# A change to a kernel

A Trainium2 kernel in raw Bass. Each change is traced through the code before it is run; then its result is given, and at the end why.

## The inputs

From the reference program:

~~~python
D_MODEL = 1024
BATCH = 1
SEQ = 1024
DEPTH = 2
DEC_BATCH = 8
DEC_SEQ = 8
PAST_LEN = 512
PAGE_SIZE = 128
N_MIXERS = 2
N_GDN = (DEPTH + 1) // 2
N_NSA = DEPTH // 2
GDN_HEADS = 8
GDN_DK = 128
GDN_DV = 128
GDN_CONV = 4
GDN_CHUNK = 64
GDN_QKV = GDN_HEADS * (2 * GDN_DK + GDN_DV)
GDN_IN = GDN_QKV + GDN_HEADS * GDN_DV + 2 * GDN_HEADS
NSA_HEADS = 16
NSA_KV_GROUPS = 2
NSA_HPG = NSA_HEADS // NSA_KV_GROUPS
NSA_DH = 64
NSA_KV_DIM = NSA_KV_GROUPS * NSA_DH
CMP_LEN = 32
CMP_STRIDE = 16
CMP_HID = 256
SEL_BLOCK = 64
SEL_TOP = 16
WINDOW = 512
Q_BLOCK = 128
NSA_IN = NSA_HEADS * NSA_DH + 6 * NSA_KV_DIM + 3 * NSA_HEADS
D_FF = ((-(-8 * D_MODEL // 3) + 255) // 256) * 256
RMS_EPS = 1e-6
L2_EPS = 1e-6
NEG_BIG = -1e30
kernel_name = 'hybrid_gdn_nsa_decoder_step'
~~~

The reference program's inputs, by name, type and shape:

~~~text
x_prompt: float32 [1, 1024, 1024]
x_sample: float32 [8, 8, 1024]
cache_nsa_kv: float32 [1, 40, 128, 4, 2, 64]
cache_nsa_win: float32 [1, 8, 512, 2, 2, 64]
state_gdn: float32 [1, 8, 8, 128, 128]
state_gdn_conv: float32 [1, 8, 3, 3072]
page_table: int32 [8, 4]
norm1_w: float32 [2, 1024]
norm2_w: float32 [2, 1024]
final_norm_w: float32 [1024]
gdn_w_in: float32 [1, 1024, 4112]
gdn_conv_w: float32 [1, 4, 3072]
gdn_A_log: float32 [1, 8]
gdn_dt_bias: float32 [1, 8]
gdn_norm_w: float32 [1, 128]
gdn_w_out: float32 [1, 1024, 1024]
nsa_w_in: float32 [1, 1024, 1840]
nsa_pe_k: float32 [1, 32, 64]
nsa_pe_v: float32 [1, 32, 64]
nsa_cmp_w1_k: float32 [1, 2048, 256]
nsa_cmp_w2_k: float32 [1, 256, 64]
nsa_cmp_w1_v: float32 [1, 2048, 256]
nsa_cmp_w2_v: float32 [1, 256, 64]
nsa_w_out: float32 [1, 1024, 1024]
ffn_w_in: float32 [2, 1024, 5632]
ffn_w_out: float32 [2, 2816, 1024]
~~~

## The kernel

This version passes the check below. Parts that the changes do not touch are left out, as marked.

~~~python
from contextlib import ExitStack
import numpy as np
import concourse.bass as bass
from concourse import mybir
F32 = mybir.dt.float32
I32 = mybir.dt.int32
ALU = mybir.AluOpType
ACT = mybir.ActivationFunctionType
AX = mybir.AxisListType
ds = bass.ds
P = 128
D = 1024
KD = D // P
TP = 1024
NB, TS = 8, 8
NS = NB * TS
NT = TP + NS
HG = 8
# ... lines 19 to 24 left out
DH = 64
NPG = 4
NPHYS = 40
NCMP = 63
# ... lines 29 to 32 left out
CONST = {}
def const_table():
    cols = []
    def add(name, a):
        a = np.asarray(a, np.float32)
        full = np.zeros((P, a.shape[1]), np.float32)
        full[:a.shape[0]] = a
        CONST[name] = (sum(c.shape[1] for c in cols), a.shape[1])
# ... lines 41 to 48 left out
    same = (i8 // TS) == (j8 // TS)
# ... lines 50 to 76 left out
def open_core(nc, ctx, io):
# ... lines 78 to 82 left out
    def sb(name, cols):
        return ctx.enter_context(nc.sbuf_tensor(name, [P, cols], F32))
    c.ct = sb("consts", NCONST)
    c.xT = sb("xT", KD * NT)[:, :].rearrange("p (k t) -> p k t", k=KD)
    c.xn = sb("xn", KD * NT)[:, :].rearrange("p (k t) -> p k t", k=KD)
    c.xTf = c.xT.rearrange("p k t -> p (k t)")
    c.xnf = c.xn.rearrange("p k t -> p (k t)")
    c.normw = sb("normw", P)[:, :]
    c.convw = sb("convw", 96)[:, :]
    c.W = 32900
# ... lines 93 to 98 left out
    c.ps = ctx.enter_context(nc.psum_tensor("ps", [P, 4096], F32))
# ... lines 100 to 103 left out
def const(c, name):
    o, w = CONST[name]
    return c.ct[:, o:o + w]
def take(c, cols):
    a = c.work[:, c.at:c.at + cols]
    c.at += cols
    assert c.at <= c.W, c.at
    return a
def bank(c, b, n=1):
    return c.ps[:, 512 * b:512 * (b + n)]
# ... lines 114 to 124 left out
def sems(nc, ctx, c, *names):
    c.n += 1
    new = [nc.alloc_semaphore(f"{n}_{c.n}") for n in names]
    c.open_sems += new
    return new
# ... lines 130 to 137 left out
    rows = take(c, 9 * D).rearrange("p (t d) -> p t d", t=9)
# ... lines 139 to 141 left out
        ld, ldc, tr, ev, zero, cpy = sems(nc, ctx, c, "loaded", "consts_loaded", "turned", "evacuated", "zeroed", "zero2")
# ... lines 143 to 157 left out
            def _(pool):
                pool.memset(vec[:, :], 0.0).then_inc(zero, 1)
# ... lines 160 to 164 left out
            def _(pe):
                pe.wait_ge(ldc, 16)
                pe.wait_ge(ld, 9 * 16)
                for n, (src, dst) in enumerate(jobs):
                    if n >= 8:
                        pe.wait_ge(ev, n - 7)
                    r = src.shape[0]
                    pe.transpose(bank(c, n % 8)[:, 0:r], src, const(c, "ident")[0:r, 0:r]).then_inc(tr, 1)
            @block.vector
            def _(dve):
                for n, (src, dst) in enumerate(jobs):
                    dve.wait_ge(tr, n + 1)
                    w = dst.shape[1]
                    dve.tensor_copy(dst, bank(c, n % 8)[:, 0:w]).then_inc(ev, 1)
# ... lines 179 to 185 left out
        acc = proj_psum(c, 0)
# ... lines 187 to 197 left out
            def _(pe):
                for k in range(KD):
                    pe.wait_ge(sqr, k + 1)
                    for n, ((o, w), a) in enumerate(zip(CH, acc)):
                        mm = pe.matmul(a, const(c, "ones"), sq[:, k % 2, o:o + w], start=(k == 0), stop=(k == KD - 1))
                    mm.then_inc(ss, 1)
            @block.vector
            def _(dve):
                dve.wait_ge(root, 3)
                dve.reciprocal(rt[:, :], rt[:, :]).then_inc(inv, 1)
                dve.wait_ge(inv, 1)
                for k in range(KD):
                    dve.scalar_tensor_tensor(out=out[:, k, :], in0=c.xT[:, k, :], scalar=c.normw[:, which * 8 + k:which * 8 + k + 1],
                                             in1=rt[:, :], op0=ALU.mult, op1=ALU.mult).then_inc(done, 1)
# ... lines 212 to 242 left out
def out_stage(c, nk, src, rhs, wbuf, wl, issued, p, after=None, back=None):
# ... lines 244 to 247 left out
        mm0, mm1, free0, free1, last, upd, sqd, added, summed, root, inv, done = sems(
            nc, ctx, c, "tile0_done", "tile1_done", "tile0_taken", "tile1_taken", "last_tile_chunk", "last_rows_updated", "rows_squared",
            "squares_added", "squares_summed", "rooted", "inverted", "normed")
# ... lines 251 to 330 left out
HK = KD // 2
HT = NT // 2
SUB = HT // 2
# ... lines 334 to 383 left out
        mixed, wmix, wstep, mm, av, dv, pv = sems(
            nc, ctx, c, "tokens_mixed", "weights_mixed", "weights_chain", "product_done", "scalar_done", "vector_done", "hidden_multiplied")
# ... lines 386 to 545 left out
    rows = take(c, 2 * P)
# ... lines 547 to 565 left out
            def _(pool):
                pool.memset(ba, 0.0).then_inc(z, 1)
                pool.memset(gs, 0.0).then_inc(z, 1)
                pool.memset(tot, 0.0).then_inc(z, 1)
# ... lines 570 to 638 left out
CONV_STEP = 2
# ... lines 640 to 655 left out
E_Q, E_K, E_V = [[(3 * j + m + 1) * UNIT for m in range(3)] for j in range(3)]
# ... lines 657 to 681 left out
        self.X, self.Y, self.Z = [512 * b for b in banks]
# ... lines 683 to 707 left out
    A, B, Dp, E0, E1, S = g0.X, g0.Y, g0.Z, g1.X, g1.Y, g1.Z
# ... lines 709 to 716 left out
    def ps(base, g, k, height=None, width=None):
        width = width or g.r
        return c.ps[0:(height or g.r), base + k * width:base + (k + 1) * width]
    def cols(a, g, height=None):
# ... lines 721 to 723 left out
    def psg(base, g, width=None):
# ... lines 725 to 736 left out
        (made, taken, hist, conv, sil, sqd, rooted, nconv, kq, vz, vt) = sems(
            nc, ctx, c, "unit_projected", "unit_taken", "history_set", "conv_done", "activated", "squared",
            "root_ready", "conv_rows_kept", "key_query_ready", "gate_ready", "values_ready")
        (p1, a1, egr, e2d, e2r, ltr, xrd, p2, zfree, scaled) = sems(
            nc, ctx, c, "turned_products", "tail_keys", "decays_from_start", "differences", "decays", "l_ready", "x_begun",
            "query_key", "scores_kept", "keys_scaled")
        pr, psr, yr, xr, mlr = [sems(nc, ctx, c, *[f"{n}_group{g}" for g in range(2)]) for n in
                                ("p_product", "p_copied", "y_products", "x_updated", "l_masked")]
# ... lines 745 to 750 left out
        (oc, osq, oss, ort, yd, dc, pc, first_step) = sems(
            nc, ctx, c, "o_copied", "o_squared", "o_summed", "o_rooted", "y_done", "vector_chain", "params_copied", "first_conv_chain")
# ... lines 753 to 847 left out
                            pe.transpose(ps(g.Z, g, k, width=P), blk(kT, g, k, P), const(c, "ident"))
# ... lines 849 to 851 left out
                            mm = pe.transpose(ps(g.X, g, k, width=P), blk(vT, g, k, P), const(c, "ident"))
# ... lines 853 to 920 left out
                    pe.transpose(ps(gs.Z, gs, 0, width=P), blk(kT, gs, 0, P), const(c, "ident"))
                    pe.transpose(ps(gs.Y, gs, 0, width=P), blk(vT, gs, 0, P), const(c, "ident")).then_inc(s1, 1)
# ... lines 923 to 1151 left out
                    def settle(ins):
                        n_chain[0] += 1
                        ins.then_inc(dc, 1)
                        dve.wait_ge(dc, i * CHAIN + n_chain[0])
# ... lines 1156 to 1177 left out
                        settle(dve.tensor_tensor(grp(xt, g), mask("ident", g), grp(xt, g), ALU.subtract))
# ... lines 1179 to 1217 left out
                            settle(dve.tensor_tensor(blk(xt, gs, 0), const(c, "ident")[0:NS, 0:NS], blk(xt, gs, 0), ALU.subtract))
# ... lines 1219 to 1342 left out
        back, tr, ev, st_, ow0, ow1 = sems(nc, ctx, c, "residual_back", "turned", "evacuated", "conv_stored", "out_w0_loaded", "out_w1_loaded")
        with nc.Block() as block:
            @block.sync
            def _(sp):
                sp.dma_start(wo[0], w_out[:, :, 0:P]).then_inc(ow0, 16)
                sp.dma_start(wo[1], w_out[:, :, P:2 * P]).then_inc(ow1, 16)
                sp.dma_start(c.xTf, park).then_inc(back, 16)
                sp.wait_ge(ev, 24)
                sp.dma_start(io["out8"][0, 0], conv_rows[0:3, :]).then_inc(st_, 16)
                sp.dma_start(io["out9"][0].rearrange("b r f -> (b r) f"), conv_rows[3:27, :]).then_inc(st_, 16)
            @block.tensor
            def _(pe):
                for n in range(24):
                    if n >= 8:
                        pe.wait_ge(ev, n - 7)
                    pe.transpose(bank(c, n % 8)[0:27, 0:P], c.newconv[:, n * 27:(n + 1) * 27], const(c, "ident")).then_inc(tr, 1)
            @block.vector
            def _(dve):
                for n in range(24):
                    dve.wait_ge(tr, n + 1)
                    dve.tensor_copy(conv_rows[0:27, n * P:(n + 1) * P], bank(c, n % 8)[0:27, 0:P]).then_inc(ev, 1)
# ... lines 1364 to 1370 left out
def final_stage(c, before):
    nc, io = c.nc, c.io
    c.at = 0
    rows = take(c, 9 * D).rearrange("p (t d) -> p t d", t=9)
    jobs = [(t, k) for t in range(9) for k in range(KD)]
    with ExitStack() as ctx:
        tr, ev, st_, normed, summed, root, inv = sems(nc, ctx, c, "turned", "evacuated", "rows_stored", "normed", "squares_summed", "rooted",
# ... lines 1378 to 1392 left out
            def _(dve):
                normalise(c, dve, before, 1, inv, 1, normed)
                dve.wait_ge(root, 1)
                normalise(c, dve, before, 2, inv, 2, normed)
            @block.scalar
            def _(act):
                act.wait_ge(summed, 1)
                root_of(c, act, before, 2, 6).then_inc(root, 1)
                for n, (t, k) in enumerate(jobs):
                    act.wait_ge(tr, n + 1)
                    r = P if t < 8 else NS
                    act.activation(rows[0:r, t, k * P:(k + 1) * P], bank(c, n % 8)[0:r, 0:P], ACT.Copy).then_inc(ev, 1)
# ... lines 1405 to 1418 left out
    a.qTf = take(c, HG * NT)
    a.qT = a.qTf.rearrange("p (k t) -> p k t", k=HG)
    a.kvT = take(c, 6 * NT).rearrange("p (k t) -> p k t", k=6)
    a.rows = take(c, 9 * 6 * P).rearrange("p (t f) -> p t f", t=9)
    a.gates = take(c, 9 * 48).rearrange("p (t f) -> p t f", t=9)
    a.kc = take(c, 320)
    a.vcp = take(c, P)
# ... lines 1426 to 1449 left out
def nsa_project(c, a, pre, before):
# ... lines 1451 to 1456 left out
    NQ, NK = HG // 2, 3
# ... lines 1458 to 1494 left out
            def _(act):
                act.wait_ge(summed, 1)
                root_of(c, act, before, 2, 6).then_inc(root, 1)
# ... lines 1498 to 1517 left out
    with ExitStack() as ctx:
        gm, gd, tr, ev, gst, vn, st = sems(nc, ctx, c, "gates_multiplied", "gates_done", "turned", "evacuated",
# ... lines 1520 to 1559 left out
            def _(act):
                act.wait_ge(gm, 1)
                act.activation(a.gates[:, 0:8, :], bank(c, 0)[:, 0:384].rearrange("p (t f) -> p t f", t=8), ACT.Sigmoid).then_inc(gd, 1)
                act.activation(a.gates[0:NS, 8, :], bank(c, 0)[0:NS, 384:432], ACT.Sigmoid).then_inc(gd, 1)
            @block.vector
            def _(dve):
                for n, (t, k) in enumerate(jobs):
                    dve.wait_ge(tr, n + 1)
                    r = P if t < 8 else NS
                    dve.tensor_copy(a.rows[0:r, t, k * P:(k + 1) * P], bank(c, 1 + n % 7)[0:r, 0:P]).then_inc(ev, 1)
def compress_stage(c, a):
# ... lines 1571 to 1573 left out
    NW = NPAIR // 8
# ... lines 1575 to 1580 left out
    bias = take(c, 4)
# ... lines 1582 to 1588 left out
    with ExitStack() as ctx:
        wl = sems(nc, ctx, c, *[f"w1_piece{q}_loaded" for q in range(PIECES)])
        pgl = sems(nc, ctx, c, *[f"pages{q}_loaded" for q in range(4)])
        pgs = sems(nc, ctx, c, *[f"pool_pages{q}_loaded" for q in range(4)])
        w2l, pel, tr, kept, pm, bc, hd, om, od = sems(
            nc, ctx, c, "w2_loaded", "positions_loaded", "turned", "pairs_kept", "piece_multiplied", "bias_copied",
            "hidden_done", "out_product", "out_copied")
        with nc.Block() as block:
            def fetch_pages(eng, kind, mine, landed):
                for q in range(4):
                    if kind:
                        eng.wait_ge(tr, 5 + 2 * q)
                    for n in mine:
                        hf, slot = n % 2, 4 * q + n // 2
                        page = eng.value_load(c.pages[0:1, q * 8 + n:q * 8 + n + 1], min_val=0, max_val=NPHYS - 1)
                        eng.dma_start(ring[hf * 64:hf * 64 + 64, slot], pool_d[ds(page, 1), kind].rearrange("o t q f -> (o t) q f")).then_inc(
# ... lines 1605 to 1621 left out
            def _(pool):
                fetch_pages(pool, 0, (0, 1), pgs)
                fetch_pages(pool, 1, (0, 1), pgs)
            @block.tensor
            def _(pe):
                def pairs(kind):
                    pe.wait_ge(pel, 32)
                    for n in range(JOBS):
                        if n >= 4:
                            pe.wait_ge(kept, kind * JOBS + n - 3)
                        b = bank(c, 4 + n % 4)
                        if n < 2:
                            for q in range(2):
                                mm = pe.matmul(b[q * DH:(q + 1) * DH, :], const(c, "ident")[:, n * DH:(n + 1) * DH], a.kvT[:, kind, q:TP:2],
                                               start=True, stop=True)
                        elif n == 2:
                            mm = pe.transpose(b[:, 0:LJ], pos[:, kind, :], const(c, "ident")[0:LJ, 0:LJ])
                        else:
# ... lines 1640 to 1642 left out
                            for s in range(4):
                                for par in range(2):
                                    mm = pe.matmul(b[par * DH:(par + 1) * DH, s * P:(s + 1) * P],
                                                   ring[:, 4 * q + s, par, g * DH:(g + 1) * DH], const(c, "ident"), start=True, stop=True)
                        mm.then_inc(tr, 1)
                def hidden(kind):
                    pe.wait_ge(kept, (kind + 1) * JOBS)
# ... lines 1650 to 1665 left out
                pe.wait_ge(kept, 2 * JOBS)
                for g in range(2):
                    for hf in range(2):
                        mm = pe.matmul(bank(c, 4)[g * DH:(g + 1) * DH, 0:NW], w2[:, 0, hf, :], hid[:, g * 2 + hf, :],
                                       start=(hf == 0), stop=(hf == 1))
                mm.then_inc(om, 1)
                hidden(1)
                pe.wait_ge(hd, 2)
                pe.wait_ge(od, 1)
# ... lines 1675 to 1682 stand in the diff
            def _(dve):
                def phases(g, first, n):
                    return xp[:, g, :, first // NPH:(first + n) // NPH].rearrange("p h m -> p m h")
                def keep_pairs(kind):
                    if kind:
                        dve.wait_ge(pm, PIECES)
                    for n in range(JOBS):
                        dve.wait_ge(tr, kind * JOBS + n + 1)
                        b = bank(c, 4 + n % 4)
                        if n < 2:
                            dve.tensor_copy(phases(n, 0, 512), b.rearrange("p (m h) -> p m h", h=NPH)).then_inc(kept, 1)
                        elif n == 2:
                            dve.tensor_copy(phases(0, NPAIR, LJ), b[:, 0:LJ].rearrange("p (m h) -> p m h", h=NPH))
                            dve.tensor_copy(phases(1, NPAIR, LJ), b[:, 0:LJ].rearrange("p (m h) -> p m h", h=NPH)).then_inc(kept, 1)
                        else:
                            q, g = (n - 3) // 2, (n - 3) % 2
                            dve.tensor_copy(phases(g, 512 * (q + 1), 512), b.rearrange("p (m h) -> p m h", h=NPH)).then_inc(kept, 1)
                def keep_bias(kind):
                    dve.wait_ge(pm, PIECES * (kind + 1))
                    if kind:
                        dve.wait_ge(hd, 1)
# ... lines 1704 to 1709 stand in the diff
                dve.wait_ge(om, 1)
# ... lines 1711 to 1717 stand in the diff
            @block.scalar
            def _(act):
                fetch_pages(act, 0, (2, 3, 4), pgl)
                fetch_pages(act, 1, (2, 3, 4), pgl)
                for kind in range(2):
                    act.wait_ge(bc, kind + 1)
                    if kind:
                        act.wait_ge(om, 1)
                    for n in range(4):
                        ins = act.activation(hid[:, n, :], bank(c, n)[:, 0:NW], ACT.Silu, bias=bias[:, n:n + 1])
                    ins.then_inc(hd, 1)
# ... lines 1729 to 1932 stand in the diff
    spare = a.rows.rearrange("p t f -> p (t f)")
    ring = [spare[:, n * 1024:(n + 1) * 1024].rearrange("p (n f) -> p n f", n=NPG) for n in range(6)]
    kv, wn = ring[0:3], ring[3:6]
    c.at = a.free
    kT = take(c, 2 * PAST)
    qb, knew, kcb, vcb, vnb = [[take(c, n) for _ in range(2)] for n in (NS, 2 * TS, 32, P, 2 * P)]
    pts = [take(c, 512) for _ in range(3)]
    small = [take(c, 12) for _ in range(2)]
    nmax, rsum, rc, coef = [[t[:, 3 * n:3 * n + 3] for t in small] for n in range(4)]
    ob = [take(c, P) for _ in range(2)]
    dead = a.kvT[:, 0:2, :].rearrange("p k t -> p (k t)")
    NPB = 2 * SK + NCMPS
    pb = [dead[:, n * NPB:(n + 1) * NPB] for n in range(2)]
# ... lines 1946 to 1952 left out
    with ExitStack() as ctx:
        kl = sems(nc, ctx, c, *[f"pages{n}_loaded" for n in range(3)])
        wl = sems(nc, ctx, c, *[f"window{n}_loaded" for n in range(3)])
        kt_, ktc, qc, sc, mk, mx, ex, cf, tr, ev, ev2, pv, cb, ot, od, vc = sems(
            nc, ctx, c, "keys_turned", "keys_copied", "inputs_copied", "scores_done", "masked", "maxima_ready", "probs_ready", "coefficients",
            "probs_turned", "turned_kept", "last_turned_kept", "outputs_done", "combined", "out_turned", "out_kept", "combine_chain")
        with nc.Block() as block:
            @block.gpsimd
            def _(pool):
                for b in range(NB):
                    if b >= 3:
                        pool.wait_ge(pv, b - 2)
                    for n in range(NPG):
                        page = pool.value_load(c.pages[0:1, b * NPG + n:b * NPG + n + 1], min_val=0, max_val=NPHYS - 1)
                        pool.dma_start(kv[b % 3][:, n, :], pool_d[ds(page, 1), :, 256:512].rearrange("o p f -> p (o f)")).then_inc(kl[b % 3], 16)
            @block.sync
            def _(sp):
                for b in range(NB):
                    if b >= 3:
                        sp.wait_ge(pv, b - 2)
                    sp.dma_start(wn[b % 3], win_d[b]).then_inc(wl[b % 3], 16)
            @block.tensor
            def _(pe):
# ... lines 1976 to 1985 left out
                def scores(b):
                    q, kn, kc = qb[b % 2], knew[b % 2], kcb[b % 2]
                    if b:
                        pe.wait_ge(ex, b)
                    pe.wait_ge(ktc, b + 1)
                    pe.wait_ge(qc, b + 1)
# ... lines 1992 to 2001 left out
                    mm.then_inc(sc, 1)
                def turn(b, x):
                    for m, (kind, n, col, w) in enumerate(GR[x]):
                        mm = pe.transpose(bank(c, 5 + x % 2)[0:w, m * P:(m + 1) * P], pb[b % 2][:, col:col + w], const(c, "ident"))
                    mm.then_inc(tr, 1)
                def products(b, x):
                    for m, (kind, n, col, w) in enumerate(GR[x]):
                        br = "csw".index(kind)
# ... lines 2010 to 2056 left out
            def _(dve):
# ... lines 2058 to 2067 left out
                def maxima(b):
                    dve.wait_ge(sc, b + 1)
                    for o, m in ((S0 + PAST, "s_new_add"), (WNEW, "s_new_add"), (W0, "s_far_add")):
                        dve.tensor_tensor(c.ps[:, o:o + TS], c.ps[:, o:o + TS], const(c, m), ALU.add).then_inc(mk, 1)
                    dve.wait_ge(mk, 3 * b + 3)
                    for br, (o, _, n) in enumerate(RANGE):
                        dve.tensor_reduce(nmax[b % 2][:, br:br + 1], c.ps[:, o:o + n], AX.X, ALU.max, negate=True).then_inc(mx, 1)
                def keep(b, x):
# ... lines 2076 to 2080 left out
                    while lo < len(ws):
# ... lines 2082 to 2084 left out
                        ins = dve.tensor_copy(pts[x][0:ws[lo], lo * P:hi * P], bank(c, 5 + x % 2)[0:ws[lo], lo * P:hi * P])
                        lo = hi
                    ins.then_inc(ev, 1)
                def coefficients(b):
                    n = b % 2
                    dve.wait_ge(ex, b + 1)
                    dve.reciprocal(rc[n], rsum[n]).then_inc(cf, 1)
                    dve.wait_ge(cf, 2 * b + 1)
                    dve.tensor_tensor(coef[n], rc[n], a.sgates[:, b * 3:b * 3 + 3], ALU.mult).then_inc(cf, 1)
                def combine(b):
                    n = b % 2
                    o = ob[n]
                    acc = bank(c, 7)
# ... lines 2098 to 2110 left out
                def keep_output(b):
                    dve.wait_ge(ot, b + 1)
                    xo = c.xn[:, :, b * TS + TP:b * TS + TP + TS]
                    dve.tensor_copy(xo[0:DH], bank(c, 6)[0:DH, 0:NS].rearrange("p (h t) -> p h t", h=HG))
                    dve.tensor_copy(xo[DH:P], bank(c, 6)[DH:P, NS:P].rearrange("p (h t) -> p h t", h=HG)).then_inc(od, 1)
# ... lines 2116 to 2130 left out
            def _(act):
# ... lines 2132 to 2136 left out
                def exps(b):
# ... lines 2138 to 2142 left out
                    for br, (o, d, w) in enumerate(RANGE):
                        ins = act.activation(pb[n][:, d:d + w], c.ps[:, o:o + w], ACT.Exp, bias=nmax[n][:, br:br + 1],
                                             accum_out=rsum[n][:, br:br + 1])
                    ins.then_inc(ex, 1)
                def keep_last(b):
# ... lines 2148 to 2150 left out
                    for m, (_, _, _, w) in enumerate(GR[2]):
                        ins = act.activation(pts[2][0:w, m * P:(m + 1) * P], bank(c, 5)[0:w, m * P:(m + 1) * P], ACT.Copy)
# ... lines 2153 to 2161 left out
def nsa_layer(c, pre, before):
# ... lines 2163 to 2171 left out
    def src(m, j):
# ... lines 2173 to 2215 left out
~~~

## The check

Each version is built for the chip and then run in the instruction-level simulator with its race detector on. The run must end, and the outputs must be finite and agree with the reference within bounds. A version can fail by a data race, a semaphore race, a deadlock, NaN or inf, wrong values, a read of memory that it has not written, or a refusal by the build. The simulator fills memory that was never written with NaN and refuses most reads of bytes that still belong to an earlier tile.

## Change 1, to the kernel above

~~~diff
--- before.py
+++ after.py
@@ -1675,8 +1675,9 @@
                 for n in range(9):
                     m, o = (NCMP, 0) if n == 0 else (NCMPS, 64 + 32 * (n - 1))
                     for g in range(2):
+                        r = slice(g * DH, g * DH + m) if n == 0 else slice(0, m)
                         for hf in range(2):
-                            mm = pe.matmul(bank(c, 4 + n // 4)[0:m, (n % 4) * P + g * DH:(n % 4) * P + (g + 1) * DH],
+                            mm = pe.matmul(bank(c, 4 + n // 4)[r, (n % 4) * P + g * DH:(n % 4) * P + (g + 1) * DH],
                                            hid[:, g * 2 + hf, o:o + m], w2[:, 1, hf, :], start=(hf == 0), stop=(hf == 1))
                 mm.then_inc(om, 1)
             @block.vector
@@ -1704,6 +1705,7 @@
                     for n in range(4):
                         ins = dve.tensor_copy(bias[:, n:n + 1], bank(c, n)[:, NW:NW + 1])
                     ins.then_inc(bc, 1)
+                dve.memset(a.vcp, 0.0)
                 keep_pairs(0)
                 keep_bias(0)
                 keep_pairs(1)
@@ -1711,7 +1713,8 @@
                 dve.tensor_copy(a.kc, bank(c, 4)[:, 0:NW]).then_inc(od, 1)
                 keep_bias(1)
                 dve.wait_ge(om, 2)
-                dve.tensor_copy(a.vcp[0:NCMP, :], bank(c, 4)[0:NCMP, 0:P])
+                for g in range(2):
+                    dve.tensor_copy(a.vcp[g * DH:g * DH + NCMP, g * DH:(g + 1) * DH], bank(c, 4)[g * DH:g * DH + NCMP, g * DH:(g + 1) * DH])
                 dve.tensor_copy(a.vcs[0:NCMPS, 0:3 * P], bank(c, 4)[0:NCMPS, P:4 * P])
                 dve.tensor_copy(a.vcs[0:NCMPS, 3 * P:7 * P], bank(c, 5)[0:NCMPS, :])
                 dve.tensor_copy(a.vcs[0:NCMPS, 7 * P:], bank(c, 6)[0:NCMPS, 0:P]).then_inc(od, 1)
@@ -1729,204 +1732,267 @@
 def prompt_attention(c, a):
     nc = c.nc
     c.at = a.free
-    qs = [a.kvT[:, n, 0:TP] for n in range(2)]
-    pr = [take(c, 1024 + 640 + 64) for _ in range(2)]
-    pts = [take(c, 512) for _ in range(2)]
-    ot = [take(c, P) for _ in range(2)]
-    nmax, rsum, rc, coef = take(c, 6), take(c, 6), take(c, 6), take(c, 6)
     QT = TP // P
-    UNITS = [(i, g) for i in range(QT) for g in range(2)]
-    NU = len(UNITS)
-    NHALF = 2 * NU
-    def blocks(k):
-        i, g = UNITS[k // 2]
-        w0 = max(0, i - 4)
-        if k % 2 == 0:
-            return [("s", n, 128 * n, P) for n in range(i + 1)]
-        return [("w", n, 1024 + 128 * (n - w0), P) for n in range(w0, i + 1)] + [("c", 0, 1664, NCMP)]
-    FLOW = []
-    for k in range(NHALF):
-        bl = blocks(k)
-        FLOW += [(k, bl[n:n + 4]) for n in range(0, len(bl), 4)]
-        if k % 4 == 1 and k > 4:
-            FLOW.append(((k - 5) // 4, None))
-    FLOW.append((QT - 1, None))
-    NF = len(FLOW)
-    taken = [x for x in range(NF) if FLOW[x][1]]
-    outs = [x for x in range(NF) if not FLOW[x][1]]
-    NT_, NO = len(taken), len(outs)
-    S, W = 0, 1024
+    steps = []
+    for t in range(HG):
+        steps.append((t, "c", None))
+        for i in range(QT):
+            steps += [(t, "s", i), (t, "w", i)]
+    NK = len(steps)
+    dead = a.kvT[:, 0:2, :].rearrange("p k t -> p (k t)")
+    pts = [dead[:, n * 512:(n + 1) * 512] for n in range(3)]
+    low = dead[:, 1536:1536 + 3 * P // 2].bitcast(mybir.dt.bfloat16)
+    ident_low, causal_low, far_low = [low[:, n * P:(n + 1) * P] for n in range(3)]
+    probs = {"s": [[take(c, TP) for g in range(2)] for _ in range(2)], "w": [[take(c, 5 * P) for g in range(2)] for _ in range(2)]}
+    pc = a.rows[:, 0:QT, 4 * P:5 * P]
+    pct = a.rows[:, 0:QT, 0:P]
+    small = take(c, 8 * 2 * 4 + 3 * 16)
+    nmax, rsum, rc, coef = [[small[:, 16 * n + 2 * m:16 * n + 2 * m + 2] for m in range(8)] for n in range(4)]
+    cmax, csum, ccoef = [small[:, 64 + 16 * n:64 + 16 * (n + 1)] for n in range(3)]
+    gates = a.gates.rearrange("p t f -> p (t f)")
+    def first_block(i):
+        return max(0, i - 4)
+    def count(k):
+        t, kind, i = steps[k]
+        return i + 1 if kind == "s" else i + 1 - first_block(i)
+    def buf(k, g):
+        return probs[steps[k][1]][steps[k][2] % 2][g]
+    def slot(k):
+        return 2 * (steps[k][2] % 2) + (steps[k][1] == "w")
+    def groups(k):
+        if steps[k][1] == "c":
+            return [[(i, None) for i in range(4 * x, 4 * x + 4)] for x in range(2)]
+        bl = [(n, g) for n in range(count(k)) for g in range(2)]
+        return [bl[x:x + 4] for x in range(0, len(bl), 4)]
+    TAKER = {0: "v", 1: "v", 2: "a", 3: "a"}
+    turns, kept_v, kept_a = {}, {}, {}
+    nt = nv = na = 0
+    for k in range(NK):
+        for x in range(len(groups(k))):
+            nt += 1
+            turns[k, x] = nt
+            if TAKER[x] == "v":
+                nv += 1
+                kept_v[k, x] = nv
+            else:
+                na += 1
+                kept_a[k, x] = na
     with ExitStack() as ctx:
-        qc, sc, mx, ex, tr, kept, okept, pv, cb, dc, mc = sems(
-            nc, ctx, c, "queries_copied", "scores_done", "maxima_ready", "probs_ready", "group_turned", "group_kept", "output_kept",
-            "unit_multiplied", "combined", "vector_chain", "masked")
+        low_ready, sc0, sc1, mx0, mx1, ex0, ex1, cst, cf, scaled, tr, kv, ka, unit, od = sems(
+            nc, ctx, c, "masks_ready", "scores0_done", "scores1_done", "maxima0_ready", "maxima1_ready", "probs0_ready", "probs1_ready",
+            "chain", "coefficients", "probs_scaled", "group_turned", "group_kept_vector", "group_kept_scalar", "unit_multiplied", "output_kept")
+        sc, mx, ex = (sc0, sc1), (mx0, mx1), (ex0, ex1)
         with nc.Block() as block:
             @block.tensor
             def _(pe):
-                def scores(t, k):
-                    i, g = UNITS[k // 2]
-                    q = qs[g][:, i * P:(i + 1) * P]
-                    w0, n = (max(0, i - 4), i + 1) if k % 2 else (0, i + 1)
-                    base, tile = (W, 4) if k % 2 else (S, 2)
-                    cols = (n - w0) * P
-                    for o in range(0, cols, 512):
-                        m = min(512, cols - o)
-                        mm = pe.matmul(c.ps[:, base + o:base + o + m], q, a.kvT[:, tile, w0 * P + o:w0 * P + o + m], start=True, stop=True)
-                    if k % 2:
-                        mm = pe.matmul(c.ps[:, W + 640:W + 640 + NCMP], q, a.kc[:, 0:NCMP], start=True, stop=True)
-                    mm.then_inc(sc, 1)
-                def products(t, x):
-                    k, gr = FLOW[x]
-                    if gr is None:
+                def scores(k):
+                    t, kind, i = steps[k]
+                    if kind == "c":
+                        if k:
+                            for g in range(2):
+                                pe.wait_ge(ex[g], k)
+                        pe.nop(nofuse=True)
+                        for i in range(QT):
+                            for g in range(2):
+                                r = slice(g * DH, (g + 1) * DH)
+                                mm = pe.matmul(c.ps[:, 1024 * g + i * NCMP:1024 * g + (i + 1) * NCMP],
+                                               a.qTf[r, t * NT + i * P:t * NT + (i + 1) * P], a.kc[r, 0:NCMP], start=True, stop=True)
+                                if i == QT - 1:
+                                    mm.then_inc(sc[g], 1)
                         return
-                    u, g = k // 2, UNITS[k // 2][1]
-                    o = c.ps[:, 3072 + 512 * (u % 2):3072 + 512 * (u % 2) + 384]
-                    pe.wait_ge(kept, t * NT_ + taken.index(x) + 1)
-                    for m, b in enumerate(gr):
-                        kind, kb, col, w = b
-                        same = [y for y in blocks(k) if y[0] == kind]
-                        br = "csw".index(kind)
-                        v = a.vcp[0:NCMP, :] if kind == "c" else a.rows[:, kb, 384:512] if kind == "s" else a.rows[:, kb, 640:768]
-                        mm = pe.matmul(o[:, br * P:(br + 1) * P], pts[x % 2][0:w, m * P:(m + 1) * P], v, start=(b == same[0]), stop=(b == same[-1]))
-                    if k % 2 and gr[-1][0] == "c":
-                        mm.then_inc(pv, 1)
-                with pe.Fori(0, HG) as t:
-                    pe.wait_ge(qc, t + 1)
-                    scores(t, 0)
-                    scores(t, 1)
-                    for x, (k, gr) in enumerate(FLOW):
-                        turned = c.ps[:, 2048 + 512 * (x % 2):2048 + 512 * (x % 2) + 512]
-                        if gr is None:
-                            if x == NF - 1:
-                                products(t, x - 1)
-                            pe.wait_ge(cb, t * NU + 2 * k + 2)
-                            pe.transpose(turned[:, 0:P], ot[k % 2], const(c, "ident")).then_inc(tr, 1)
-                            if x < NF - 1:
-                                products(t, x - 1)
+                    w0 = 0 if kind == "s" else first_block(i)
+                    n = count(k)
+                    for g in range(2):
+                        pe.wait_ge(ex[g], k)
+                        pe.matmul(c.ps[:, 1024 * g + (n - 1) * P:1024 * g + n * P], ident_low, causal_low, start=True, stop=False,
+                                  skip_group_check=True)
+                        if kind == "w" and i >= 4:
+                            pe.matmul(c.ps[:, 1024 * g:1024 * g + P], ident_low, far_low, start=True, stop=False, skip_group_check=True)
+                    pe.nop(nofuse=True)
+                    tile = 2 if kind == "s" else 4
+                    for o in range(0, n * P, 512):
+                        m = min(512, n * P - o)
+                        masked = o + m == n * P or (kind == "w" and i >= 4)
+                        for g in range(2):
+                            r = slice(g * DH, (g + 1) * DH)
+                            mm = pe.matmul(c.ps[:, 1024 * g + o:1024 * g + o + m], a.qTf[r, t * NT + i * P:t * NT + (i + 1) * P],
+                                           a.kvT[r, tile, w0 * P + o:w0 * P + o + m], start=not masked, stop=True, skip_group_check=True)
+                            if o + m == n * P:
+                                mm.then_inc(sc[g], 1)
+                def turn(k, x):
+                    t, kind, i = steps[k]
+                    if x == 0:
+                        pe.wait_ge(scaled, k + 1)
+                        pe.nop(nofuse=True)
+                    for m, (n, g) in enumerate(groups(k)[x]):
+                        if kind == "c":
+                            src = pc[:, n, :]
+                        else:
+                            src = buf(k, g)[:, n * P:(n + 1) * P]
+                        mm = pe.transpose(bank(c, 4 + x % 3)[:, m * P:(m + 1) * P], src, const(c, "ident"))
+                    mm.then_inc(tr, 1)
+                def group_ready(k, x):
+                    if TAKER[x] == "v":
+                        pe.wait_ge(kv, kept_v[k, x])
+                    else:
+                        pe.wait_ge(ka, kept_a[k, x])
+                def turns_of(k):
+                    t, kind, i = steps[k]
+                    if kind == "s" and i == 0:
+                        for x in range(2):
+                            group_ready(k - 1, x)
+                    for x in range(min(3, len(groups(k)))):
+                        turn(k, x)
+                    if kind == "w":
+                        pe.matmul(bank(c, 7)[:, 0:P], a.vcp, pct[:, i, :], start=False, stop=False, skip_group_check=True)
+                def products(k, x):
+                    t, kind, i = steps[k]
+                    w0 = 0 if kind == "s" else first_block(i)
+                    col = 3 if kind == "s" else 5
+                    group_ready(k, x)
+                    pe.nop(nofuse=True)
+                    last = x == len(groups(k)) - 1
+                    for m, (n, g) in enumerate(groups(k)[x]):
+                        f = slice(g * DH, (g + 1) * DH)
+                        mm = pe.matmul(bank(c, 7)[f, 0:P], a.rows[:, w0 + n, col * P + g * DH:col * P + (g + 1) * DH],
+                                       pts[x % 3][:, m * P:(m + 1) * P], start=(kind == "s" and n == 0),
+                                       stop=(kind == "w" and n == count(k) - 1), skip_group_check=True)
+                    if last and kind == "w":
+                        mm.then_inc(unit, 1)
+                def products_of(k):
+                    t, kind, i = steps[k]
+                    if kind == "c":
+                        return
+                    if kind == "s" and k > 2:
+                        pe.wait_ge(od, t * QT + i)
+                    for x in range(min(3, len(groups(k)))):
+                        products(k, x)
+                    if len(groups(k)) > 3:
+                        pe.nop(nofuse=True)
+                        turn(k, 3)
+                        products(k, 3)
+                pe.wait_ge(low_ready, 1)
+                for k in range(NK + 3):
+                    if k < NK:
+                        scores(k)
+                    if 3 <= k:
+                        products_of(k - 3)
+                    if 2 <= k < NK + 2:
+                        turns_of(k - 2)
+            @block.vector
+            def _(dve):
+                chain = [0]
+                def settle(ins):
+                    chain[0] += 1
+                    ins.then_inc(cst, 1)
+                    dve.wait_ge(cst, chain[0])
+                def gates_of(t, i, br):
+                    o = t * 3 + i * 48 + br
+                    return gates[:, o:o + 25:24]
+                def maxima(k):
+                    t, kind, i = steps[k]
+                    for g in range(2):
+                        dve.wait_ge(sc[g], k + 1)
+                        if kind == "c":
+                            s = c.ps[:, 1024 * g:1024 * g + QT * NCMP]
+                            o, _ = CONST["cmp_add0"]
+                            settle(dve.tensor_tensor(s, s, c.ct[:, o:o + QT * NCMP], ALU.add))
+                            s3 = s.rearrange("p (i n) -> p i n", i=QT)
+                            m = cmax[:, g * QT:(g + 1) * QT]
+                            settle(dve.tensor_reduce(m, s3, AX.X, ALU.max, negate=True))
+                            dve.tensor_tensor(pc[:, :, g * DH:g * DH + NCMP], s3, m.rearrange("p (i o) -> p i o", o=1).to_broadcast([P, QT, NCMP]),
+                                              ALU.add).then_inc(mx[g], 1)
+                        else:
+                            dve.tensor_reduce(nmax[slot(k)][:, g:g + 1], c.ps[:, 1024 * g:1024 * g + count(k) * P], AX.X, ALU.max,
+                                              negate=True).then_inc(mx[g], 1)
+                def coefficients(k):
+                    t, kind, i = steps[k]
+                    for g in range(2):
+                        dve.wait_ge(ex[g], k + 1)
+                    if kind == "c":
+                        v = pc.rearrange("p i (g n) -> p g i n", g=2)[:, :, :, 0:NCMP]
+                        for g in range(2):
+                            ins = dve.tensor_reduce(csum[:, g * QT:(g + 1) * QT], v[:, g], AX.X, ALU.add)
+                        settle(ins)
+                        settle(dve.reciprocal(csum, csum))
+                        settle(dve.tensor_tensor(ccoef.rearrange("p (g i) -> p g i", g=2), csum.rearrange("p (g i) -> p g i", g=2),
+                                                 a.gates[:, 0:QT, t * 3:t * 3 + 25:24].rearrange("p i g -> p g i"), ALU.mult))
+                        dve.tensor_tensor(ccoef[:, 0:QT + 1:QT], ccoef[:, 0:QT + 1:QT], const(c, "row_has_cmp").to_broadcast([P, 2]),
+                                          ALU.mult).then_inc(cf, 1)
+                    else:
+                        settle(dve.reciprocal(rc[slot(k)], rsum[slot(k)]))
+                        dve.tensor_tensor(coef[slot(k)], rc[slot(k)], gates_of(t, i, 1 if kind == "s" else 2), ALU.mult).then_inc(cf, 1)
+                def keep(k):
+                    for x, gr in enumerate(groups(k)):
+                        if TAKER[x] != "v":
                             continue
-                        if gr[0] == blocks(k)[0]:
-                            pe.wait_ge(ex, t * NHALF + k + 1)
-                            if k + 2 < NHALF:
-                                scores(t, k + 2)
-                        if x >= 2 and FLOW[x - 2][1] is None:
-                            pe.wait_ge(okept, t * NO + outs.index(x - 2) + 1)
-                        if gr[0][0] == "c":
-                            pe.nop(nofuse=True)
-                        for m, (kind, kb, col, w) in enumerate(gr):
-                            mm = pe.transpose(turned[0:w, m * P:(m + 1) * P], pr[(k // 2) % 2][:, col:col + w], const(c, "ident"))
-                        mm.then_inc(tr, 1)
-                        if gr[0] == blocks(k)[0] and k % 2 == 0 and k >= 4:
-                            pe.wait_ge(cb, t * NU + k // 2 - 1)
-                        if x:
-                            products(t, x - 1)
+                        dve.wait_ge(tr, turns[k, x])
+                        n = len(gr) * P
+                        if steps[k][1] == "c":
+                            out = pct[:, 4 * x:4 * x + 4, :]
+                            ins = dve.tensor_copy(out, bank(c, 4 + x % 3).rearrange("p (i n) -> p i n", i=4))
+                        else:
+                            ins = dve.tensor_copy(pts[x % 3][:, 0:n], bank(c, 4 + x % 3)[:, 0:n])
+                        ins.then_inc(kv, 1)
+                dve.tensor_copy(ident_low, const(c, "ident"))
+                dve.tensor_copy(causal_low, const(c, "causal_add"))
+                dve.tensor_copy(far_low, const(c, "far_add"))
+                dve.memset(pc[:, :, :].rearrange("p i (g n) -> p i g n", g=2)[:, :, :, NCMP:DH], 0.0).then_inc(low_ready, 1)
+                for k in range(NK + 2):
+                    if k < NK:
+                        maxima(k)
+                    if 1 <= k <= NK:
+                        coefficients(k - 1)
+                    if 2 <= k:
+                        keep(k - 2)
             @block.scalar
             def _(act):
-                def exps(t, k):
-                    i, g = UNITS[k // 2]
-                    p = pr[(k // 2) % 2]
-                    o = 3 * ((k // 2) % 2)
-                    act.wait_ge(mx, t * NHALF + k + 1)
-                    if k % 2:
-                        n = i + 1 - max(0, i - 4)
-                        act.activation(p[:, 1664:1664 + NCMP], c.ps[:, W + 640:W + 640 + NCMP], ACT.Exp, bias=nmax[:, o:o + 1], accum_out=rsum[:, o:o + 1])
-                        act.activation(p[:, 1024:1024 + n * P], c.ps[:, W:W + n * P], ACT.Exp, bias=nmax[:, o + 2:o + 3],
-                                       accum_out=rsum[:, o + 2:o + 3]).then_inc(ex, 1)
+                def exps(k):
+                    t, kind, i = steps[k]
+                    for g in range(2):
+                        act.wait_ge(mx[g], k + 1)
+                        if kind == "c":
+                            v = pc[:, :, g * DH:g * DH + NCMP]
+                            act.activation(v, v, ACT.Exp).then_inc(ex[g], 1)
+                        else:
+                            n = count(k) * P
+                            act.activation(buf(k, g)[:, 0:n], c.ps[:, 1024 * g:1024 * g + n], ACT.Exp, bias=nmax[slot(k)][:, g:g + 1],
+                                           accum_out=rsum[slot(k)][:, g:g + 1]).then_inc(ex[g], 1)
+                def output(k):
+                    t, kind, i = steps[k]
+                    if kind == "w":
+                        act.wait_ge(unit, t * QT + i + 1)
+                        act.activation(c.xn[:, t, i * P:(i + 1) * P], bank(c, 7)[:, 0:P], ACT.Copy).then_inc(od, 1)
+                for k in range(NK + 3):
+                    if k < NK:
+                        exps(k)
+                    last_in = 3 <= k and len(groups(k - 3)) > 3 and steps[k - 3][1] != "c"
+                    if last_in:
+                        act.wait_ge(tr, turns[k - 3, 3])
+                        gr = groups(k - 3)[3]
+                        act.activation(pts[0][:, 0:len(gr) * P], bank(c, 4)[:, 0:len(gr) * P], ACT.Copy).then_inc(ka, 1)
+                    if 3 <= k:
+                        output(k - 3)
+                    if 2 <= k < NK + 2:
+                        for x, gr in enumerate(groups(k - 2)):
+                            if x == 2:
+                                act.wait_ge(tr, turns[k - 2, x])
+                                act.activation(pts[2][:, 0:len(gr) * P], bank(c, 6)[:, 0:len(gr) * P], ACT.Copy).then_inc(ka, 1)
+            @block.gpsimd
+            def _(pool):
+                for k in range(NK):
+                    t, kind, i = steps[k]
+                    pool.wait_ge(cf, k + 1)
+                    if kind == "c":
+                        for g in range(2):
+                            v = pc[:, :, g * DH:g * DH + NCMP]
+                            ins = pool.tensor_tensor(v, v, ccoef[:, g * QT:(g + 1) * QT].rearrange("p (i o) -> p i o", o=1).to_broadcast([P, QT, NCMP]),
+                                                     ALU.mult)
                     else:
-                        n = i + 1
-                        act.activation(p[:, 0:n * P], c.ps[:, S:S + n * P], ACT.Exp, bias=nmax[:, o + 1:o + 2], accum_out=rsum[:, o + 1:o + 2]).then_inc(ex, 1)
-                with act.Fori(0, HG) as t:
-                    exps(t, 0)
-                    exps(t, 1)
-                    for k in range(NHALF):
-                        for x in range(NF):
-                            if FLOW[x][1] is None or FLOW[x][0] != k:
-                                continue
-                            gr = FLOW[x][1]
-                            act.wait_ge(tr, t * NF + x + 1)
-                            src = c.ps[:, 2048 + 512 * (x % 2):2048 + 512 * (x % 2) + 512]
-                            full = len(gr) - (gr[-1][0] == "c")
-                            if full:
-                                ins = act.activation(pts[x % 2][:, 0:full * P], src[:, 0:full * P], ACT.Copy)
-                            if full < len(gr):
-                                cols = slice(full * P, (full + 1) * P)
-                                ins = act.activation(pts[x % 2][0:NCMP, cols], src[0:NCMP, cols], ACT.Copy)
-                            ins.then_inc(kept, 1)
-                        if k + 2 < NHALF:
-                            exps(t, k + 2)
-            @block.vector
-            def _(dve):
-                def maxima(t, k):
-                    i, g = UNITS[k // 2]
-                    o = 3 * ((k // 2) % 2)
-                    dve.wait_ge(sc, t * NHALF + k + 1)
-                    if k % 2:
-                        n = i + 1 - max(0, i - 4)
-                        d = c.ps[:, W + (n - 1) * P:W + n * P]
-                        dve.tensor_tensor(d, d, const(c, "causal_add"), ALU.add)
-                        if i >= 4:
-                            d = c.ps[:, W:W + P]
-                            dve.tensor_tensor(d, d, const(c, "far_add"), ALU.add)
-                        d = c.ps[:, W + 640:W + 640 + NCMP]
-                        dve.tensor_tensor(d, d, const(c, f"cmp_add{i}"), ALU.add).then_inc(mc, 1)
-                        dve.wait_ge(mc, t * NHALF + k + 1)
-                        dve.tensor_reduce(nmax[:, o:o + 1], d, AX.X, ALU.max, negate=True)
-                        dve.tensor_reduce(nmax[:, o + 2:o + 3], c.ps[:, W:W + n * P], AX.X, ALU.max, negate=True).then_inc(mx, 1)
-                    else:
-                        n = i + 1
-                        d = c.ps[:, S + i * P:S + n * P]
-                        dve.tensor_tensor(d, d, const(c, "causal_add"), ALU.add).then_inc(mc, 1)
-                        dve.wait_ge(mc, t * NHALF + k + 1)
-                        dve.tensor_reduce(nmax[:, o + 1:o + 2], c.ps[:, S:S + n * P], AX.X, ALU.max, negate=True).then_inc(mx, 1)
-                CHAIN = 4 * NU + 2
-                dve.memset(qs[0][DH:P, :], 0.0)
-                dve.memset(qs[1][0:DH, :], 0.0)
-                with dve.Fori(0, HG) as t:
-                    n_chain = [0]
-                    def settle(ins):
-                        n_chain[0] += 1
-                        ins.then_inc(dc, 1)
-                        dve.wait_ge(dc, t * CHAIN + n_chain[0])
-                    def coefficients(u):
-                        i, g = UNITS[u]
-                        o = 3 * (u % 2)
-                        dve.wait_ge(ex, t * NHALF + 2 * u + 2)
-                        settle(dve.reciprocal(rc[:, o:o + 3], rsum[:, o:o + 3]))
-                        ins = dve.tensor_tensor(coef[:, o:o + 3], rc[:, o:o + 3],
-                                                a.gates.rearrange("p t f -> p (t f)")[:, ds(t * 3 + (i * 48 + g * 24), 3)], ALU.mult)
-                        if u == 0 or u == 1:
-                            settle(ins)
-                            ins = dve.tensor_tensor(coef[:, o:o + 1], coef[:, o:o + 1], const(c, "row_has_cmp"), ALU.mult)
-                        settle(ins)
-                    def combine(u):
-                        i, g = UNITS[u]
-                        o = 3 * (u % 2)
-                        dve.wait_ge(pv, t * NU + u + 1)
-                        out = ot[i % 2][:, g * DH:(g + 1) * DH]
-                        acc = [c.ps[:, 3072 + 512 * (u % 2) + br * P + g * DH:3072 + 512 * (u % 2) + br * P + (g + 1) * DH] for br in range(3)]
-                        settle(dve.tensor_scalar(out, acc[0], coef[:, o:o + 1], None, ALU.mult))
-                        settle(dve.scalar_tensor_tensor(out=out, in0=acc[1], scalar=coef[:, o + 1:o + 2], in1=out, op0=ALU.mult, op1=ALU.add))
-                        dve.scalar_tensor_tensor(out=out, in0=acc[2], scalar=coef[:, o + 2:o + 3], in1=out,
-                                                 op0=ALU.mult, op1=ALU.add).then_inc(cb, 1)
-                    def keep_output(x):
-                        i = FLOW[x][0]
-                        dve.wait_ge(tr, t * NF + x + 1)
-                        dve.tensor_copy(c.xnf[:, ds(t * NT + i * P, P)], c.ps[:, 2048 + 512 * (x % 2):2048 + 512 * (x % 2) + P]).then_inc(okept, 1)
-                    dve.tensor_copy(qs[0][0:DH, :], a.qTf[0:DH, ds(t * NT, TP)])
-                    dve.tensor_copy(qs[1][DH:P, :], a.qTf[DH:P, ds(t * NT, TP)]).then_inc(qc, 1)
-                    maxima(t, 0)
-                    maxima(t, 1)
-                    for k in range(NHALF):
-                        if k + 2 < NHALF:
-                            maxima(t, k + 2)
-                        if k % 2:
-                            coefficients(k // 2)
-                        elif k >= 2:
-                            combine(k // 2 - 1)
-                        if k % 4 == 1 and k > 4:
-                            keep_output(outs[(k - 5) // 4])
-                    combine(NU - 1)
-                    keep_output(outs[-1])
-                    assert n_chain[0] == 4 * NU + 2, n_chain
+                        n = count(k) * P
+                        for g in range(2):
+                            ins = pool.tensor_scalar(buf(k, g)[:, 0:n], buf(k, g)[:, 0:n], coef[slot(k)][:, g:g + 1], None, ALU.mult)
+                    ins.then_inc(scaled, 1)
 def sample_attention(c, a):
     nc, io = c.nc, c.io
     SK = PAST + TS
~~~

### Trace

1. The diff, in order.
 - Compress, PE: for n=0 the product of group g moves to partitions `g*DH:g*DH+63` of bank 4.
 - Compress, DVE: adds `dve.memset(a.vcp, 0.0)`, and the copy of `a.vcp` becomes two diagonal blocks.
 - `prompt_attention` is rewritten: 136 unrolled steps (per t: one "c", eight "s", eight "w"). Scores of group g go to banks 2g and 2g+1, turns to banks 4 to 6, the output to bank 7. The causal and far masks are bf16 matmuls and Pool scales the probabilities. New views are `pts` and `low` in `a.kvT[:,0:2]`, and `pc` and `pct` in `a.rows`. There are 15 semaphores.

2. Compress matmul. For g=1, n=0 the output is `[64:127, 64:128]` of bank 4, M=63, starting at partition 64, a legal column tile. `start=(hf==0)` clears bank 4 in quadrants 2 and 3 only, and no group stays open across g. The copies read exactly the written rows 0:63 and 64:127. The `vcs` copies still read rows from 0, which n≥1 writes with `slice(0, m)`.

3. Is the memset of `a.vcp` ordered before the copies? It precedes every `kept` increment on the in-order DVE. The copies follow `dve.wait_ge(om, 2)`, which PE reaches only after waiting on `kept`. Rows 63 and 127 and the off-diagonal blocks therefore stay 0.

4. Memory of the new views. `dead` has 2*1088=2176 columns; `pts` takes 0:1536 and `low` 1536:1728, so both fit. Sample attention already overwrites `dead` later (2*NPB) and the first 6144 columns of `a.rows`, which are tiles 0 to 7. Attention reads value columns 3P and 5P of `rows`; `pc` is at 4P and `pct` at 0, so they are disjoint. Could a cache store from `a.rows` still be in flight? The store lines and their waits are left out.

5. Space. New takes are 4*1024+4*640+112=6768 columns, against 3456+1024+256+24=4760 before. The printed takes before it are 8704+6528+6912+432+320+128=23024, and about 1024 follow for `vcs`, leaving roughly 8800 of 32900. The rest of `a` is left out, so no total can be formed.

6. Score banks. For "c", 8*63=504 columns fit bank 2g. Each matmul has `start=True` on its own columns and accumulates nothing. Rows 0:64 write bank 0 and rows 64:128 write bank 2, so row tiles never share a bank.
 - "w", i=5, n=5: causal at 512:640 (bank 2g+1), far at 0:128 (bank 2g). Chunk 0 has `start=False`: it adds in 0:128, where bits are set, and overwrites 128:512, where `start=True` had cleared them. The Trainium skill's PSUM page states that rule for a matmul without first_mm. Chunk 512 adds.
 - "s", i=7: causal at 896:1024; chunk 0 has `start=True`; chunk 512 adds in the last block and overwrites the others.
 - "s", i=0: one block, masked.
 The mask product is ident.T @ causal, hence causal itself. Its magnitude is left out, but bf16 has fp32's exponent range.

7. Is a score bank touched by two engines? PE waits `ex[g] >= k` before writing the pair of g; ACT reads only after `mx[g]`, and DVE only after `sc[g]`. In "c" ACT works on `pc`, and its `ex` follows the last DVE read of PSUM. Closed.

8. `tr` count: iteration k runs `products_of(k-3)`, holding `turn(k-3,3)`, then turns (k-2,0..2). Emission order is (k-3,0..2), (k-3,3), (k-2,0..), as `turns` numbers them. ACT takes (k-3,2) in iteration k-1, (k-3,3) in k, then (k-2,2), as `kept_a` numbers them. DVE takes x=0,1 by step, as `kept_v` does.

9. Turn banks. `turn(j,x)` comes after `products_of(j-1)`, which waited for every kept group of j-1. After a "c", products return early, but `turns_of` of "s", i=0 calls `group_ready(k-1, x)` for both groups. `turn(k,3)` reuses bank 4 after `products(k,0)` waited for its copy. Is `pts[0]` overwritten while being read? ACT waits for the turn increment, and the skill's TensorE page states that matmuls complete in program order, so `products(k,0)` has finished.

10. Bank 7. For i the order is products of s (`start` at n=0 for each g's quadrants), the compressed matmul in `turns_of(w)`, then products of w. The compressed term therefore accumulates onto set bits in all quadrants. `unit` fires after the last block, ACT reads, and the next s waits `od >= t*8+i`. For t=0, i=1 that is 1; for t=1, i=0 it is 8, after eight outputs. `turns_of` of the following s or c writes nothing in bank 7.

11. Values. `vcp` rows g*64+n match `pct` rows from `pc` columns g*64+n; columns 63 and 127 are zeroed before `low_ready`. The output lands as features by tokens, as the removed transpose gave. Gates sit at `t*3+i*48+br` and 24 further, the old `g*24`. Columns 0 and 8 of `ccoef` are i=0 for both groups, as `row_has_cmp` needs. Does `cmp_add0` start eight adjacent tables of 63 columns? The `add` lines are left out; only the names' numbering is visible.

12. Reuse across steps. `exps(k)` overwrites a buffer of step k-4 at the nearest. PE turned that by iteration k-1 at the latest, and `sc` of k comes later. `coef` and `nmax` slots repeat at the same distance, and DVE has seen the `tr` that follows `scaled`. `pct` is rewritten for k=17 after `tr` of that step, behind the compressed matmul of k=16. DVE read-after-writes pass through `settle`. Pool waits `cf` and touches SBUF only.

13. Deadlock question, iteration k. `scores(k)` needs `ex` k from the previous ACT trip; products(k-3) need copies of trip k-1; only `ka` of x=3 needs ACT trip k, where `exps(k)` needs merely `scores(k)`, already issued. DVE `keep(k-2)` needs `scaled` from `coefficients(k-2)`, done a trip earlier. No cycle appears. The drain trips cover k-3 up to 135 on PE and ACT, and k-2 on DVE.

14. No printed line yields a fault. The riskiest new access is the accumulation in bank 7 across s, compressed and w products; the order in `products_of` and `turns_of` plus the `od` wait closes it. Residual doubt lies in unseen lines: stores of `a.rows`, adjacency of `cmp_add` and the space total. A pass is forecast.

Verdict before the run: it passes the check (chance of passing: 75 in 100).

### Result

The version passed the check.

## Why change 1 passed

A near version failed with a data race:

~~~text
PsumBankConflict: PSUM bank conflict (core 0): PE WRITE(ps) and the earlier DVE READ(ps) both use PSUM bank 4, partitions 0-31, and nothing orders them: the earlier instruction is DVE instruction #1526 and engine PE is only synchronized with DVE instructions through #1525.
Prior Instruction I-11800 : DVE TensorCopy wait:S[group_turned_29]>=1 out=[dt.float32@work_set+15232:[[32900, 128], [768, 4], [1, 128]]] in=[dt.float32@ps_set+2048:[[4096, 128], [1, 512]]]  update:S[group_kept_vector_29]++1
[cut]
~~~

From that version to this one:

~~~diff
--- before.py
+++ after.py
@@ -1839,10 +1839,10 @@
                 def turns_of(k):
                     t, kind, i = steps[k]
+                    if kind == "s" and i == 0:
+                        for x in range(2):
+                            group_ready(k - 1, x)
                     for x in range(min(3, len(groups(k)))):
                         turn(k, x)
                     if kind == "w":
-                        if i == 0:
-                            for x in range(2):
-                                group_ready(k - 2, x)
                         pe.matmul(bank(c, 7)[:, 0:P], a.vcp, pct[:, i, :], start=False, stop=False, skip_group_check=True)
                 def products(k, x):
~~~

The tightest place is bank 4 after a "c" step. `turn` writes `bank(c, 4 + x % 3)` and DVE copies groups 0 and 1 of "c" out of banks 4 and 5 into `pct`. For "s" and "w" steps, `products` calls `group_ready` on every group before the next step's turns, so those banks are free. For "c", `products_of` returns at once, and no such wait exists. The next `turns_of`, for "s" with `i == 0`, starts with `turn(k, 0)` in bank 4.

Here `group_ready(k - 1, x)` for both x stands before that turn. The same wait also orders DVE's writes of `pct` before PE's later `a.vcp`, `pct[:, i, :]` product.

The near version waited only at "w", `i == 0`, on `k - 2`. That protected the `pct` read but came after the "s" turn had written bank 4. Its message fits: PE WRITE against a DVE TensorCopy reading 512 columns from `ps_set+2048`, which is bank 4, with output `[768, 4], [1, 128]`, the shape of `pct[:, 0:4, :]`, incrementing `group_kept_vector`. PE was synchronized one DVE instruction short, through #1525.

The deciding rule, that a PE write must be ordered after another engine's read of the same bank and partitions, comes from the message and the Trainium skill's PSUM page.

The trace in hindsight. The forecast was right. Step 9 decided it: it saw that products return early after a "c" and that `turns_of` of "s", `i == 0` waits for both groups, which is exactly the line the near version lacked at that point. Step 14 named bank 7 as the riskiest access, while the near run broke in bank 4. Steps 4, 5, 6, 11 and 14 left points on lines not printed: the stores of `a.rows`, the space total, the mask magnitude and the adjacency of the `cmp_add` tables. The pass settles these for the check; it settles nothing about the chip.

To carry over. When a pipelined step kind skips the routine that normally waits for its PSUM copies, check that the wait stands before the next write to the same bank, not merely before the first read of the copied data.
